# A change to a kernel

A Trainium2 kernel in Tile. Each change is traced through the code before it is run; then its result is given, and at the end why.

## The inputs

From the reference program:

~~~python
D_MODEL = 2048
BATCH = 1
SEQ = 512
DEPTH = 1
PLE_DIM = 256
A_HEADS = 16
A_KV_GROUPS = 4
A_REP = A_HEADS // A_KV_GROUPS
HEAD_DIM = 64
A_WIDTH = A_HEADS * HEAD_DIM
A_KV_WIDTH = A_KV_GROUPS * HEAD_DIM
CMP_LEN = 32
CMP_STRIDE = 16
CMP_RATIO = CMP_LEN // CMP_STRIDE
SEL_BLOCK = 64
SEL_TOP_N = 16
WINDOW = 512
Q_BLOCK = 128
FORCE_BONUS = 1000.0
B_WIDTH = D_MODEL // 2
B_GROUPS = 8
B_GROUP_DIM = B_WIDTH // B_GROUPS
B_CHUNK = 128
N_BRANCHES = 2
NEG = -1e30
EPS = 1e-6
IN_SPLITS = [A_WIDTH,
             6 * A_KV_WIDTH,
             3 * A_HEADS,
             A_WIDTH,
             2 * B_WIDTH,
             B_WIDTH,
             N_BRANCHES * D_MODEL]
IN_WIDTH = int(sum(IN_SPLITS))
SPLIT_IDX = [int(c) for c in np.cumsum(IN_SPLITS)[:-1]]
kernel_name = "hybrid_nsa_gmlp_gated_block"
_drawn_inputs = setup_inputs
def setup_inputs(seed: int = 0) -> dict:
    key = jax.random.key(seed)
    ks = jax.random.split(key, 24)
    f32 = jnp.float32
    nrm = lambda k, shape, sc: jax.random.normal(k, shape, f32) * sc
    L = DEPTH
    return {
        "x": nrm(ks[0], (BATCH, SEQ, D_MODEL), 1.0),
        "p": nrm(ks[1], (DEPTH, BATCH, SEQ, PLE_DIM), 1.0),
        "norm_g": 1.0 + nrm(ks[2], (L, D_MODEL), 0.05),
        "w_in": nrm(ks[3], (L, D_MODEL, IN_WIDTH), D_MODEL ** -0.5),
        "cmp_pe_k": nrm(ks[4], (L, CMP_LEN, HEAD_DIM), 0.1),
        "cmp_w1_k": nrm(ks[5], (L, CMP_LEN, HEAD_DIM, HEAD_DIM), (CMP_LEN * HEAD_DIM) ** -0.5),
        "cmp_w2_k": nrm(ks[6], (L, HEAD_DIM, HEAD_DIM), HEAD_DIM ** -0.5),
        "cmp_pe_v": nrm(ks[7], (L, CMP_LEN, HEAD_DIM), 0.1),
        "cmp_w1_v": nrm(ks[8], (L, CMP_LEN, HEAD_DIM, HEAD_DIM), (CMP_LEN * HEAD_DIM) ** -0.5),
        "cmp_w2_v": nrm(ks[9], (L, HEAD_DIM, HEAD_DIM), HEAD_DIM ** -0.5),
        "ln_v_g": 1.0 + nrm(ks[10], (L, B_WIDTH), 0.05),
        "ln_v_b": nrm(ks[11], (L, B_WIDTH), 0.02),
        "sgu_w": nrm(ks[12], (L, B_GROUPS, B_CHUNK, B_CHUNK), B_CHUNK ** -0.5),
        "sgu_b": 1.0 + nrm(ks[13], (L, B_GROUPS, B_CHUNK), 0.05),
        "w_up_a": nrm(ks[14], (L, A_WIDTH, D_MODEL), A_WIDTH ** -0.5),
        "w_up_b": nrm(ks[15], (L, B_WIDTH, D_MODEL), B_WIDTH ** -0.5),
        "w_out": nrm(ks[16], (L, D_MODEL, D_MODEL), D_MODEL ** -0.5),
        "w_ple": nrm(ks[17], (L, PLE_DIM, D_MODEL), PLE_DIM ** -0.5),
        "w_ple_gate": nrm(ks[18], (L, D_MODEL, D_MODEL), D_MODEL ** -0.5),
        "final_g": 1.0 + nrm(ks[19], (D_MODEL,), 0.05),
    }
def setup_inputs(seed=0):
    import zlib
    import numpy as np
    out = dict(_drawn_inputs(seed))
    spreads = {}
    factors = {'norm_g': 2.693,
     'cmp_pe_k': 8.0,
     'cmp_w1_k': 4.451,
     'cmp_w2_k': 4.421,
     'cmp_pe_v': 21.044,
     'ln_v_g': 8.0,
     'ln_v_b': 33.621,
     'sgu_b': 6.026}
    for name, (base, spread) in spreads.items():
        noise = np.random.default_rng([zlib.crc32(name.encode()), seed]).standard_normal(out[name].shape)
        drawn = base * np.exp(spread * noise) if base else spread * noise
        out[name] = __import__('jax').numpy.asarray(drawn.astype(out[name].dtype))
    for name, factor in factors.items():
        out[name] = (out[name] * factor).astype(out[name].dtype)
    return out
~~~

## The kernel

This version passes the check below. Parts that the changes do not touch are left out, as marked.

~~~python
import math
from collections import deque
from contextlib import ExitStack
from functools import partial
import numpy as np
import concourse.bass as bass
import concourse.tile as tile
from concourse import mybir
from concourse._compat import with_exitstack
from concourse.masks import make_identity
F32 = mybir.dt.float32
F32R = mybir.dt.float32r
# ... lines 13 to 17 left out
P = 128
S = 512
D = 2048
TT = S // P
KT = D // P
HEADS = 16
GROUPS = 4
HD = 64
NCMP = 32
EPS = 1e-6
MASKED = -3.0e32
C_Q, C_KV, C_G, C_ZA, C_UV, C_ZB, C_M = 0, 1024, 2560, 2608, 3632, 5680, 6704
SLOPE = [float(v) for v in np.power(
    np.float32(2.0), -8.0 * np.arange(1, HEADS + 1, dtype=np.float32) / HEADS).astype(np.float32)]
class Job:
    def __init__(self, name, kind, w, c0, cols, kt, act, evac, banks=None, tail=0, c2=None,
                 pairs=("15", "63", "7", "24"), after=None, made=None, order=None):
        self.name, self.kind, self.w, self.c0, self.cols, self.kt = name, kind, w, c0, cols, kt
        self.pairs, self.after, self.made, self.order = pairs, after, made, order
# ... lines 37 to 48 left out
def products(job):
    return [(p, j) for pair in job.pairs for j in range(job.kt // 4) for p in pair]
# ... lines 51 to 53 left out
def kernel_body(ctx: ExitStack, tc: tile.TileContext, x, p, norm_g, w_in,
# ... lines 55 to 59 left out
    norm_g, w_in, ln_g, ln_b, sgu_w, sgu_b = norm_g[0], w_in[0], ln_g[0], ln_b[0], sgu_w[0], sgu_b[0]
# ... lines 61 to 64 left out
    stream = ctx.enter_context(tc.tile_pool(name="stream", bufs=3))
    acts = ctx.enter_context(tc.tile_pool(name="acts", bufs=1))
    psum = ctx.enter_context(tc.tile_pool(name="psum", bufs=2, space=PSUM))
    def bank(kind, name):
        return psum.tile([P, 512], F32, tag=kind, name=name)
# ... lines 70 to 83 left out
    actp = ctx.enter_context(tc.tile_pool(name="actp", bufs=1, side="right"))
# ... lines 85 to 111 left out
    def high(hi, src, scale=None):
# ... lines 113 to 116 left out
    def low(hi, lo, src, scale=None):
# ... lines 118 to 122 left out
    def split(hi, lo, src, scale=None, later=False):
        high(hi, src, scale)
        if later:
            deferred.append(lambda: low(hi, lo, src, scale))
        else:
            low(hi, lo, src, scale)
    lo_t, hi_t = slice(0, 256), slice(256, 512)
    jobs, subs, loads = [], [], []
    background = deque()
    rings = {"raw": 3, "b11": 4, "b12": 4, "more": 4}
    ring_loads = {tag: [] for tag in rings}
    last_sub, before = [], []
    def add_load(tag, src, n, cols):
        r = ring_loads[tag]
        before.append(r[-rings[tag]] if len(r) >= rings[tag] else None)
        r.append(len(loads))
        loads.append((tag, src, n, cols))
        last_sub.append(None)
        return len(loads) - 1
    def weights(job, k, n, c0):
        if job.order:
            k = job.order[k]
        return job.w[k * P:(k + n) * P, c0:c0 + job.cols].rearrange("(k p) c -> p k c", p=P)
    def add_job(job):
        jobs.append(job)
        if job.kind == "S":
# ... lines 149 to 158 stand in the diff
            for pair in job.pairs:
                for j in range(half // 2):
                    for p in pair:
                        for tag in NEEDS[p]:
                            tag = job.b(p) if tag is None else tag
                            if (tag, j) not in ld:
                                r, c = rows[tag[:3]]
                                ld[tag, j] = add_load(tag if r == 0 else "raw",
# ... lines 167 to 172 left out
        first = 0
# ... lines 174 to 180 left out
    raw, parts = {}, {}
    state = {"loads": 0, "sum": 0, "high": 0, "low": 0, "ahead": 0, "more": 1, "pops": 2, "due": 0}
    def load_to(i):
        while state["loads"] <= min(i, len(loads) - 1):
            tag, src, n, cols = loads[state["loads"]]
            if tag == "raw":
                t = stream.tile([P, n, cols], F32, tag="raw", name="raw")
# ... lines 188 to 201 left out
    quad = {}
    def open_quad(*names):
        for name in names:
            st = quad["x" + name] = ExitStack()
            quad[name] = st.enter_context(tc.tile_pool(name="quad_" + name, bufs=1))
    def close_quad(*names):
        for name in names:
            quad.pop("x" + name).close()
            del quad[name]
    def sum_to(i):
# ... lines 212 to 218 stand in the diff
                       "7": ("b11", "b12", "b11"), "4": ("b12", "b21", "b12")}[p]
            nc.vector.tensor_tensor(out=b[o], in0=b[x], in1=b[y], op=ALU.subtract)
# ... lines 221 to 227 stand in the diff
    def split_to(i, more=1):
        while state["high"] < len(subs):
            h = state["high"]
            job, k, n, ld = subs[h]
            if h > (i if job.kind == "S" else i + more):
                break
            sum_to(h)
            if job.kind == "S":
# ... lines 236 to 245 left out
        while state["low"] <= min(i, len(subs) - 1):
            job, k, n, ld = subs[state["low"]]
# ... lines 248 to 264 left out
    def gemm():
        si = 0
        for job in jobs:
            if job.kind == "S":
                sets = {}
                quad["spare"] = "g"
                half = job.kt // 2
# ... lines 272 to 380 left out
        def f(ps):
            st = [stream.tile([P, S], F32R, tag=tag, name="kw" + tag, bufs=n) for tag, n in (("hi", 4), ("lo", 3))]
            split(*st, ps)
            store_keys(st, 1, a)
        return f
    mix = {}
    def mtile(tag, shape, dtype, name):
        return mix["pool"].tile(shape, dtype, tag=tag, name=name, bufs=2 if tag == "v" else 1)
    def evac_vw(ps):
        w = {}
        def part(t):
            def f():
                o = (quad["pool"].tile([P, GROUPS, 2 * HD], F32R, tag="hs", name="vw", bufs=3) if t > 1 else
                     mtile("v", [P, GROUPS, 2 * HD], F32R, "vw"))
                if t == 2:
                    w["g"] = mtile("g1", [P, TT, 48], F32, "gates")
                split(o[:, :, 0:HD], o[:, :, HD:], ps[t][:, :256].rearrange("p (g d) -> p g d", g=GROUPS), later=True)
                nc.scalar.activation(w["g"][:, t], ps[t][:, 256:304], AF.Tanh, scale=0.5)
                deferred.append(lambda: nc.gpsimd.dma_start(v_dram[:, 1, t], o))
            return f
# ... lines 401 to 411 stand in the diff
                h = 2 * ft + hh
                sc = 0.125 / SLOPE[h]
                if ft == 0:
                    q = quad["pool"].tile([P, S], F32R, tag="hs", name="q", bufs=3) if hh else mtile("g0", [P, S], F32R, "q")
                elif ft == 1:
                    q = stream.tile([P, S], F32R, tag="hi", name="q", bufs=4)
                else:
                    q = new_q(h)
# ... lines 420 to 454 left out
    dram = ctx.enter_context(tc.tile_pool(name="dram", bufs=1, space=bass.MemoryType.DRAM))
    spill = dram.tile([S, D], F32, name="spill")
    ob_dram = dram.tile([P, 2, 8, S], F32R, name="ob_d")
    s3_dram = dram.tile([P, 2, 8, 256], F32R, name="s3_d")
    x12_dram = dram.tile([P, 2, 8, 256], F32R, name="x12_d")
# ... lines 460 to 472 stand in the diff
        def f(ps):
            o = pl_in["out"][:, cg]
            for t in ((0, 1, 2, 3), (2, 3, 0, 1))[cg % 4 == 2]:
                if "dddd dddd aaaa adad".split()[cg][t] == "a":
                    nc.scalar.copy(o[:, t], ps[t])
                else:
                    nc.vector.tensor_copy(o[:, t], ps[t])
# ... lines 480 to 482 left out
    for cg in range(4):
        job = Job(f"pl{cg}", "N", w_ple, 512 * cg, 512, 2, lambda k: (pl_in["h"][:, k], pl_in["l"][:, k]),
                  evac_ple(cg), (xs, ys)[cg % 2])
# ... lines 486 to 498 left out
    def block(t, c):
        return slice(t * P, t * P + P), slice(c, c + 512)
    def later(f):
        deferred.append(lambda: deferred.append(f))
    def part_act(p, k, t):
# ... lines 504 to 507 left out
        if p == "7":
# ... lines 509 to 515 stand in the diff
                tag, pool, bufs = {"1": ("s1", quad["pool"], 2), "5": ("hi", stream, 4), "6": ("lo", stream, 3)}[p]
                keep[p] = [pool.tile([P, 512], F32, tag=tag, name="keep" + p, bufs=bufs) for _ in range(2)]
                for t in range(2):
                    nc.scalar.copy(keep[p][t], ps[t])
            elif p in "372":
                other, row, c = {"3": ("6", 0, 512), "7": ("5", 2, 512), "2": ("1", 0, 0)}[p]
                for t in range(2):
                    o = place(row + t, c) if place else keep[other][t]
                    if minus and c:
# ... lines 525 to 527 left out
                        nc.vector.tensor_tensor(out=o, in0=ps[t], in1=keep[other][t], op=ALU.add)
                    later(lambda o=o, t=t: final(row + t, c, o, o))
# ... lines 530 to 536 stand in the diff
    def final_vn(t, c, o, src):
        nc.scalar.activation(o, src, AF.Gelu_apprx_tanh)
        def rest():
            nc.vector.bn_stats(bst[:, t, c // 512], o)
            nc.gpsimd.dma_start(vn_dram[block(t, c)], o)
        later(rest)
    def final_zb(t, c, o, src):
        g = mix["pool"].tile([P, 512], F32, tag="v", name="g", bufs=2)
        nc.scalar.activation(g, src, AF.Tanh, scale=0.5)
# ... lines 546 to 550 left out
    def block_job(n, w, c, evac, kt=KT, act=part_act, **kw):
        add_job(Job(n, "S", w, c, 512, kt, act, evac, tuple(turns[0]), **kw))
        turns.rotate(-1)
# ... lines 554 to 561 left out
    for n, c, final in (("u", C_UV, final_u), ("vn", C_UV + 1024, final_vn), ("zb", C_ZB, final_zb)):
# ... lines 563 to 571 left out
        return (oa_slot[p][:, i, k, t * P:t * P + P] for i in range(2))
    gate_dram = [dram.tile([S, D], F32, name=f"gate{n}") for n in range(2)]
# ... lines 574 to 580 stand in the diff
            for q in range(2):
                for i, a in enumerate((act_h, act_l)):
                    nc.gpsimd.dma_start(a(slice(4 * q, 4 * q + 4), hi_t), x12_dram[:, i, 4 * q:4 * q + 4])
        elif j == 3 and p in "56":
            nc.gpsimd.dma_start(*((ob_h, key_dram[0]) if p == "5" else (ob_l, key_dram[1])))
        elif (p, j) == ("2", 0):
            first_places()
        elif (p, j) == ("4", 0):
# ... lines 589 to 605 stand in the diff
    up_tiles = {}
    def nothing():
        pass
# ... lines 609 to 617 stand in the diff
                                       op0=ALU.add, op1=ALU.mult)
    def final_ub(i):
        def f(t, c, o, src):
            cg = i + c // 256
            gated(o, 1, cg, t, src)
            later(lambda: nc.gpsimd.dma_start(y_dram[block(t, 512 * cg)], o))
        return f
    def place_ua(i):
# ... lines 626 to 632 stand in the diff
        def f(t, c, o, src):
            cg = i + c // 256
            gated(o, 0, cg, t, src)
            later(lambda: nc.gpsimd.dma_start(o, y_dram[block(t, 512 * cg)], accum_op=ALU.add))
# ... lines 637 to 653 stand in the diff
        add_job(Job(name, "S", w, 0, 512, 8, act, evac, banks, made=made,
                    after=lambda p, j: after_up.get((name, p, j), nothing)()))
    made = make("ub", w_up_b)
    for i in range(2):
        up_job(f"ub{i}", w_up_b, made(i), ob_act, evac_quad(final_ub(i), minus=True), ("sto", "tos")[i])
    made = make("ua", w_up_a)
    for i in range(2):
        up_job(f"ua{i}", w_up_a, made(i), oa_act, evac_quad(final_ua(i), place_ua(i), minus=True), ("ost", "sto")[i])
# ... lines 662 to 672 left out
    for cg in range(2):
# ... lines 674 to 690 left out
        nc.scalar.activation(o, src, AF.Tanh, scale=0.5)
    def place_sg(t, c):
        cg = 2 if c else 1
        if cg not in sg_tiles:
            sg_tiles[cg] = place("h3" if c else "h2", F32)
# ... lines 696 to 702 left out
    waiting = [lambda: final_weigh(2, TT - 1)]
    def evac_last(ps, t):
# ... lines 705 to 724 left out
        def put(cg):
            c = slice(512 * cg, 512 * cg + 512)
            rows, o = out[t * P:t * P + P, c], x2_tiles[cg][:, t]
# ... lines 728 to 736 left out
        for cg in (0, 1, 2):
# ... lines 738 to 758 left out
    def parts_later(hi, lo, src, then=None):
# ... lines 760 to 763 left out
        def first():
            high(hi, src)
            deferred.append(second)
        deferred.append(first)
    def new_sum():
        return quad["pool"].tile([P, 2, 256], F32, tag="s1", name="sum", bufs=2)
# ... lines 770 to 799 left out
    def s4_chunk(c, new_sum=new_sum):
        k1, k2 = slice(2 * c, 2 * c + 2), slice(2 * c + 8, 2 * c + 10)
        w = {}
        def first():
            o = w["o"] = new_sum()
            sub(o, act_h(k2, lo_t), sum_part("6", k1, lo_t))
            sub(o, o, sum_part("6", k1, hi_t))
# ... lines 807 to 812 left out
    with tc.tile_pool(name="xin", bufs=4, side="right") as xin:
# ... lines 814 to 879 left out
        for cg in range(4):
# ... lines 881 to 894 left out
    def new_s4(q, dtype=F32R):
        t = s4p.tile([P, 4, S], dtype, tag=f"s4{q}", name=f"s4{q}")
        return t
    open_quad("pool", "b12", "b11")
    ph_mix = ExitStack()
    mix["pool"] = ph_mix.enter_context(tc.tile_pool(name="mix", bufs=1))
# ... lines 901 to 918 left out
    def sgu_items():
        w = {}
        def load():
            w["bn"] = quad["pool"].tile([8, P], F32, tag="s1", name="bn", bufs=2)
# ... lines 923 to 926 left out
            t = w["tri"] = mtile("w", [P, P], F32, "tri")
# ... lines 928 to 933 stand in the diff
            deferred.append(lambda: nc.vector.tensor_copy(sgu_bt, b[:, :8]))
        def mask(hf):
            def f():
                b = bank("g", "ps_w")
                for j in range(4):
                    nc.tensor.transpose(b[:, j * P:j * P + P], w["wn"][hf][:, j], ident)
                def store():
                    o = mtile(f"g{hf}", [P, 4, P], F32, "ws")
                    nc.vector.tensor_tensor(out=o, in0=b.rearrange("p (g t) -> p g t", g=4),
                                            in1=w["tri"].unsqueeze(1).to_broadcast([P, 4, P]), op=ALU.mult)
                    nc.gpsimd.dma_start(ws_dram[:, 4 * hf:4 * hf + 4], o)
                deferred.append(store)
# ... lines 946 to 950 left out
            def f():
                t[n, c] = mtile("v", [P, 8, HD], F32, "w1r")
                src = (w1_k, w1_v)[n].rearrange("l d e -> (l d) e").rearrange("(m p) e -> p m e", p=P)
                nc.gpsimd.dma_start(t[n, c], src[:, 8 * c:8 * c + 8])
            return f
        def parts(n, c):
            def f():
                st = [mtile(f"g{i}", [P, 8, HD], F32R, "w1p") for i in range(2)]
                def store():
                    for i, o in enumerate(st):
                        nc.gpsimd.dma_start(w1_dram[:, :, i, c, n], o)
                parts_later(*st, t[n, c], store)
# ... lines 963 to 971 left out
            def f():
                c = 512 + P * i if i < 4 else P * (i - 4)
                t[i] = mtile("v", [P, TT, P], F32, "kv")
                if i >= 4:
                    nc.gpsimd.dma_start(t[i], kv_dram[:, c:c + P].rearrange("(t p) c -> p t c", p=P))
                    return
                for h in range(2):
                    for r in range(2):
                        nc.gpsimd.dma_start(t[i][:, 2 * h + r].rearrange("p (e d) -> p e d", e=2), kv_dram[
                            256 * h:256 * h + 256, c + HD * r:c + HD * r + HD].rearrange("(p e) d -> p e d", e=2))
# ... lines 982 to 1000 left out
            def f():
                t["v", a] = mtile("v", [P, 2, 256], F32, "vs")
                nc.gpsimd.dma_start(t["v", a], kv_dram[256 * a:256 * a + 256, 256:512].rearrange("(t p) c -> p t c", p=P))
            return f
        def values_parts(i):
            def f():
                o = mtile(f"g{i % 2}", [P, GROUPS, 2 * HD], F32R, "vsp")
                split(o[:, :, 0:HD], o[:, :, HD:], t["v", i // 2][:, i % 2].rearrange("p (g d) -> p g d", g=GROUPS), later=True)
                deferred.append(lambda: nc.gpsimd.dma_start(v_dram[:, 0, i], o))
# ... lines 1010 to 1034 left out
    def chain_items():
# ... lines 1036 to 1042 left out
            def f():
                if o == 0:
                    t["hid"] = [bank("g", f"ps_hid{i}")[:, :260] for i in range(2)]
                th, tl, w = t.pop(o)
                for c in range(2):
                    b = t["hid"][c]
                    nc.tensor.matmul(b, w[:, 0, c], th, start=o == 0, stop=False)
                    nc.tensor.matmul(b, w[:, 0, c], tl, start=False, stop=False)
                    nc.tensor.matmul(b, w[:, 1, c], th, start=False, stop=o == 7)
                if o < 7:
                    load(o + 1)
            return f
        def first():
            t["h0"] = mtile("g0", [P, 260], F32, "h0")
            nc.scalar.copy(t["h0"], t["hid"][0])
            t["w2"] = mtile("g1", [P, 2, HD], F32, "w2")
            for n, w2 in enumerate((w2_k, w2_v)):
                for i in range(2):
                    nc.gpsimd.dma_start(t["w2"][64 * n:64 * n + 64, i], w2)
# ... lines 1062 to 1068 left out
        def third():
            nc.scalar.activation(t["y"][:, 1], t["y"][:, 0], AF.Tanh, scale=0.5)
# ... lines 1071 to 1077 left out
        def fifth():
            h, w2, (lo_r, up_r) = t["h"], t["w2"], halves
            b = t["kc"] = bank("g", "ps_kc")
            nc.tensor.matmul(b[:, :128], w2[lo_r].rearrange("e i f -> e (i f)"), h[lo_r, :, 0], start=True, stop=True)
            b = t["vc"] = bank("g", "ps_vc")
            for g in range(GROUPS):
                nc.tensor.matmul(b[:, g * HD:g * HD + HD], h[up_r, g].rearrange("e r n -> e (r n)"), w2[up_r, 0],
                                 start=True, stop=True)
        def sixth():
            o = mtile("g0", [P, 2, GROUPS, NCMP], F32R, "kcp")
# ... lines 1088 to 1095 stand in the diff
        return items + [first, nothing, second, third, nothing, fourth, nothing, fifth, nothing, sixth]
    pe_items, kv_items = conv_items()
    background.extend(sgu_items() + w1_items() + pe_items)
    state["pops"] = 1
    finish("kv")
    background.extend(kv_items)
    finish("u")
    background.extend(chain_items())
# ... lines 1104 to 1112 left out
    held = {}
    def group(g):
        w = {}
        cols = slice(g * P, g * P + P)
        def grab(name, src, tag, bufs):
            w[name] = mix["pool"].tile([P, TT, P], F32, tag=tag, name="mix_" + name, bufs=bufs)
            nc.gpsimd.dma_start(w[name], src[:, cols].rearrange("(t p) c -> p t c", p=P))
        def first():
# ... lines 1121 to 1128 stand in the diff
            v = w["v"]
            for t in range(TT):
                nc.scalar.activation(v[:, t], v[:, t], AF.Identity, bias=shift[:, t:t + 1], scale=sd[:, t:t + 1])
            def affine():
                for i, op in enumerate((ALU.mult, ALU.add)):
                    nc.vector.tensor_tensor(out=v, in0=v, in1=w["ln"][:, i].unsqueeze(1).to_broadcast([P, TT, P]), op=op)
# ... lines 1135 to 1137 left out
        def spatial():
            if g < 4:
                held["a"] = bank(quad["spare"], "ps_sv")
# ... lines 1141 to 1143 left out
            def gate():
                u, z = (w[n].rearrange("p t c -> p (t c)") for n in "uz")
# ... lines 1146 to 1151 stand in the diff
            b = held["ab"[g < 4]]
# ... lines 1153 to 1163 stand in the diff
        w = {}
        def sums():
            f2, o = (mix["pool"].tile([P, S], F32, tag=tag, name="sob") for tag in ("g1", "g0"))
# ... lines 1167 to 1177 left out
        def part(pq):
            def f():
                o = w["o"][pq]
                h = mix["pool"].tile([P, S], F32R, tag="v", name="sobh", bufs=2)
                high(h, o)
# ... lines 1183 to 1190 stand in the diff
    items = []
    for g in range(4):
        items += group(g) + [nothing] + group(g + 4) + halves_sums(g)
    background.extend(items)
    state["pops"] = 1.16
    def first_places():
# ... lines 1197 to 1218 stand in the diff
        nc.gpsimd.affine_select(out=b0, in_=b0, pattern=[[-1, S]], compare_op=ALU.is_ge, fill=MASKED,
                                base=384, channel_multiplier=1)
        nc.gpsimd.iota(c0, pattern=[[-P, TT], [16, NCMP]], base=31, channel_multiplier=-1,
                       allow_small_or_imprecise_dtypes=True)
        nc.gpsimd.affine_select(out=c0, in_=c0, pattern=[[P, TT], [-16, NCMP]], compare_op=ALU.is_ge, fill=MASKED,
                                base=-31, channel_multiplier=1)
        nc.gpsimd.memset(cm, 1.0)
        nc.gpsimd.affine_select(out=cm, in_=cm, pattern=[[-16, NCMP]], compare_op=ALU.is_ge, fill=0.0,
                                base=-31, channel_multiplier=1)
    def last_places():
# ... lines 1229 to 1248 stand in the diff
    prob, obank, oc_t, pct_t = {}, {}, {}, {}
    def scores(s):
# ... lines 1251 to 1254 left out
        st = att.tile([P, 2, 2, 2], F32, tag="st", name="st", bufs=6)
# ... lines 1256 to 1315 left out
    def values(s, bi):
# ... lines 1317 to 1323 left out
        for e, (j, k) in enumerate(bl[bi]):
            w = vt[:, br[j], k, g]
            first = br[j] == 0 and bi == 0 and e == 0
# ... lines 1327 to 1331 left out
    def fold(ft, hf):
# ... lines 1333 to 1340 left out
        def add():
# ... lines 1342 to 1344 left out
            if gated:
# ... lines 1346 to 1353 stand in the diff
            flush()
        b = bank("s", "ps_c")
        for r in range(4):
            for j in range(2):
                nc.tensor.matmul(b, kcp[:, j, 96 - 32 * r:224 - 32 * r], qs[4 * g + r],
                                 start=r == 0 and j == 0, stop=r == 3 and j == 1)
        t = att.tile([P, S], F32, tag="ct", name="ct")
# ... lines 1361 to 1398 left out
    def cmp_values(ft):
        b = bank("s", "ps_c")
        nc.tensor.matmul(b, vcb[:, ft % 2], pct_t["p"], start=True, stop=True)
        t = att.tile([P, S], F32, tag="oc", name="oc")
        nc.scalar.copy(t, b)
        oc_t[ft] = t
    def load_ob(g):
        k = slice(2 * g, 2 * g + 2)
# ... lines 1407 to 1413 stand in the diff
        o, src = made_adds[i]
# ... lines 1415 to 1420 stand in the diff
        f(0)
    n = len(slots)
    credit, per_period = 0.0, (phase_b_units - 27 - 11) / (n + 3)
    for s in range(n + 3):
        events = []
# ... lines 1426 to 1433 left out
        if s < n:
            if ft % 2 == 1 and ft < 7 and j == 3:
                events.append((cmp_keys, (ft + 1) // 2))
            if ft % 2 == 1 and ft < 7 and j == 5:
                events.append((cmp_scores, (ft + 1) // 2))
            if ft % 2 == 0 and ft > 0 and j in (1, 2, 4):
                events.append(({1: cmp_softmax, 2: cmp_weigh, 4: cmp_transpose}[j], ft // 2))
            if j == (3 if ft % 2 else 5):
# ... lines 1442 to 1449 stand in the diff
            if e[0] not in off_pe:
# ... lines 1451 to 1457 left out
    ph_ab.close()
    ph_pre.close()
    open_quad("pool", "more")
    tmp_pool.update(p=quad["pool"], tag="s1", n=2)
    xp = ctx.enter_context(tc.tile_pool(name="xp", bufs=1, side="right"))
    def new_x(dtype=F32):
        t = xp.tile([P, 4, S], dtype, tag="x", name="x")
# ... lines 1465 to 1480 stand in the diff
        new_slot(p, tag)
    def oa_chunk(c):
        f1, f2 = o_row(c), o_row(c + 4)
        w = {}
        def put(src, q, scale=0.5):
            split(oa_slot[q][:, 0, c], oa_slot[q][:, 1, c], src, scale, later=True)
        def sums(i, x, y, op):
            nc.vector.tensor_tensor(out=w["t"][:, i], in0=x, in1=y, op=op)
        def sums_56():
            t = w["t"] = quad["more"].tile([P, 4, 256], F32, tag="oas", name="oas", bufs=2)
# ... lines 1491 to 1497 left out
            def f():
                put(w["t"][:, i], a)
                put(w["t"][:, i + 1], b, scale)
# ... lines 1501 to 1511 left out
    def turn_items(cg, banks):
        def turn(j):
            def f():
                if j == 0:
                    for i in "hl":
                        new_part(i, cg)
                pair = [bank(banks[i], "ps_m") for i in range(2)]
                for i, b in enumerate(pair):
                    for t in range(TT):
                        c = (j + i) * P
                        nc.tensor.transpose(b[:, t * P:t * P + P], a_tiles[cg][:, t, c:c + P], ident)
                for i, b in enumerate(pair):
                    k = 4 * cg + j + i
                    split(act_h(k), act_l(k), b, 0.5, later=True)
            return f
        return [turn(0), nothing, turn(2), nothing]
# ... lines 1528 to 1535 stand in the diff
    background.extend(lambda c=c: oa_rest(c) for c in range(4))
# ... lines 1537 to 1548 stand in the diff
    while background:
        fill(1)
    sums_of["3"] = [new_s4(q) for q in range(2)]
    for c in range(4):
        background.extend(sum_chunk(c))
# ... lines 1554 to 1561 left out
    def turn_x2(cg, banks, dest, n, third=None):
        for j in (0, 2):
            pair = [bank(banks[i], "ps_x2") for i in range(2)]
# ... lines 1565 to 1574 left out
        def f(k, pair):
            o, hi, lo = places()
            for i, b in enumerate(pair):
                nc.scalar.copy(o[:, i], b[:, hi_t])
            def store():
                for i, t in enumerate((hi, lo)):
                    nc.gpsimd.dma_start(s3x_dram[:, i, k], t)
            def subtract():
                for i, b in enumerate(pair):
                    sub(o[:, i], b[:, lo_t], o[:, i])
                parts_later(hi, lo, o, store)
            deferred.append(subtract)
# ... lines 1587 to 1592 left out
        return [stream.tile([P, 2, 256], dt, tag=tag, name="third", bufs=n)
                for dt, tag, n in ((F32, "lo", 3), (F32R, "hi", 4), (F32R, "lo", 3))]
# ... lines 1595 to 1678 left out
    background.extend(lambda t=t: final_add(0, t) for t in range(TT))
# ... lines 1680 to 1693 left out
        nc.gpsimd.dma_start(fg, bass.AP(tensor=final_g.tensor, offset=final_g.offset, ap=[[0, P], [1, D]]))
    def load_tiles():
        x2_tiles[3] = place("h2", F32)
        for t in range(TT):
            nc.gpsimd.dma_start(x2_tiles[3][:, t], x2_dram[block(t, 1536)])
    background.extend(lambda t=t: final_add(2, t) for t in range(TT))
    background.extend([nothing, load_last])
    background.extend(lambda t=t: final_add(1, t) for t in range(TT))
    background.extend([nothing, nothing, load_tiles])
    background.extend(lambda cg=cg: final_weigh(cg, TT - 1) for cg in range(2))
# ... lines 1704 to 1723 left out
~~~

## The check

Each version is built for the chip and then run in the instruction-level simulator with its race detector on. The run must end, and the outputs must be finite and agree with the reference within bounds. A version can fail by a data race, a semaphore race, a deadlock, NaN or inf, wrong values, a read of memory that it has not written, or a refusal by the build. The simulator fills memory that was never written with NaN and refuses most reads of bytes that still belong to an earlier tile. Tile gives a tile its slot at its first write; tiles of one tag take their slots in the order in which the code first writes them, while other ready work may be reordered; a deadlock over slots is found when the kernel is built. The race detector takes semaphore waits and drains, with what follows from them, as order. Queue order serves between TensorE's matmuls and transposes, except in the row-tile case below; on another engine it does not order a compute instruction's write after an earlier compute instruction's read, whatever the distance. It also counts as data races, when nothing orders them, two engines on one PSUM bank and 32-partition quadrant, reads included; two matmuls from different row tiles of one tiling mode into one bank and quadrant; and two Pool instructions in which different Q7 cores both read or both write the same 16 partitions, the cores being counted from each operand's start partition. A wait on an engine's compute instruction covers its earlier compute instructions. Most reads of SBUF or PSUM bytes last written under another tensor's name are refused, padding included.

## Change 1, to the kernel above

~~~diff
--- before.py
+++ after.py
@@ -149,10 +149,14 @@
             half, c2 = job.kt // 2, job.c2
             ld = {}
             if job.made:
-                for i, (p, j) in enumerate(products(job)):
-                    src = job.made(p, j).rearrange("(k p) c -> p k c", p=P)
-                    ld[p, j] = add_load("more" if i % 2 else "raw", src, 2, job.cols)
-                    last_sub[ld[p, j]] = len(subs)
+                for pair, names in zip(job.pairs, (("11", "t"), ("22",), ("7",), ("21",))):
+                    for j in range(half // 2):
+                        for n in names:
+                            src = job.made(n, j).rearrange("(k p) c -> p k c", p=P)
+                            ld[n, j] = add_load("more" if n in "t7" else "raw", src, 2, job.cols)
+                for p, j in products(job):
+                    for n in {"3": ("22",), "4": ("21", "t"), "1": ("11",), "7": ("7",)}.get(p, ()):
+                        last_sub[ld[n, j]] = len(subs)
                     subs.append((job, p, j, ld))
                 return
             rows = {"b11": (0, job.c0), "b12": (0, c2), "b22": (half, c2), "b21": (half, job.c0)}
@@ -212,7 +216,12 @@
         while state["sum"] <= min(i, len(subs) - 1):
             job, p, j, ld = subs[state["sum"]]
             state["sum"] += 1
-            if job.kind != "S" or job.made or p not in "5674":
+            if job.kind != "S" or p not in "5674":
+                continue
+            if job.made:
+                if p in "64":
+                    t = raw[ld["t", j]]
+                    nc.vector.tensor_tensor(out=t, in0=t, in1=raw[ld["22" if p == "6" else "21", j]], op=ALU.add)
                 continue
             b = {tag[:3]: raw[ld[tag, j]] for tag in ("b11", "b12") + (p in "64") * (job.b(p),)}
             o, x, y = {"5": ("b12", "b12", "b11"), "6": ("b12", "b22", "b12"),
@@ -221,7 +230,7 @@
     def source(i):
         job, k, n, ld = subs[i]
         if job.made:
-            return raw[ld[k, n]]
+            return raw[ld[{"1": "11", "3": "22", "7": "7", "2": "21"}.get(k, "t"), n]]
         if job.kind == "S":
             return raw[ld[{"1": "b11", "5": "b12", "6": "b12", "7": "b11", "4": "b12"}.get(k) or job.b(k), n]]
         return raw[ld[0]][:, k - ld[1]:k - ld[1] + n]
@@ -401,11 +410,11 @@
         def last():
             g = w["g"]
             nc.vector.tensor_scalar(out=g, in0=g, scalar1=1.0, scalar2=0.5, op0=ALU.add, op1=ALU.mult)
-            nc.gpsimd.dma_start(gates_dram, g)
+            nc.gpsimd.dma_start(kvg_dram[:, 512:704], g.rearrange("p t c -> p (t c)"))
         background.extend([part(t) for t in (2, 3, 0, 1)] + [last])
     qs, pre = {}, {}
     def new_q(h):
-        return pre["q"].tile([P, S], F32R, tag=f"qs{h % 6}", name=f"qs{h}")
+        return pre["qs"][:, h % 6]
     def evac_q(ft):
         def f(ps):
             for hh in range(2):
@@ -460,13 +469,15 @@
     kv_dram = dram.tile([S, 1024], F32, name="kv_d")
     key_dram = [dram.tile([P, 8, S], F32R, name=f"key{i}_d") for i in range(2)]
     v_dram = dram.tile([P, 2, TT, GROUPS, 2 * HD], F32R, name="v_d")
-    gates_dram = dram.tile([P, TT, 48], F32, name="gates_d")
+    kvg_dram = dram.tile([P, 704], F32, name="kvg_d")
+    def places_of(t):
+        return (t[:, 0:256].rearrange("p (i g n) -> p i g n", i=2, g=GROUPS), t[:, 256:512].rearrange("p (g d) -> p g d", g=GROUPS),
+                t[:, 512:704].rearrange("p (t c) -> p t c", t=TT))
     q_dram = dram.tile([P, 4, S], F32R, name="q_d")
     w1_dram = dram.tile([P, 8, 2, 2, 2, HD], F32R, name="w1_d")
     tok_dram = dram.tile([P, 8, 2, 260], F32R, name="tok_d")
-    kc_dram = dram.tile([P, 2, GROUPS, NCMP], F32R, name="kc_d")
-    vc_dram = dram.tile([P, GROUPS * HD], F32, name="vc_d")
-    sob_dram = {p: dram.tile([P, 2, 4, 256], F32R, name=f"sob{p}_d") for p in "5637"}
+    sob_dram = {pq: dram.tile([P, 2, 2, 4, 256], F32R, name=f"sob{pq}_d") for pq in ("56", "37")}
+    ln_dram = dram.tile([P, 2, 1024], F32, name="ln_d")
     y_dram = dram.tile([S, D], F32, name="y_d")
     ws_dram = dram.tile([P, 8, P], F32, name="ws_d")
     def evac_ple(cg):
@@ -509,7 +520,7 @@
             sl = slice(t * P + 256, t * P + 256 + P)
             return act_h(k, sl), act_l(k, sl)
         return sum_part(p, k, sl), sum_part(p, k, slice(t * P + 256, t * P + 256 + P))
-    def evac_quad(final, place=None, tiles=True, minus=False):
+    def evac_quad(final, place=None, tiles=True, minus=False, c21=None):
         keep = {}
         def e(p, ps):
             if p in "156":
@@ -530,7 +541,9 @@
             else:
                 for t in range(2):
                     o = place(2 + t, 0) if place else None
-                    if tiles and not place:
+                    if c21:
+                        o = c21(t)
+                    elif tiles and not place:
                         o = stream.tile([P, 512], F32, tag="hi", name="c21", bufs=4)
                     final(2 + t, 0, o, ps[t])
         return e
@@ -574,7 +587,7 @@
     def final_gate(n, c0):
         def f(t, c, o, src):
             nc.scalar.activation(o, src, AF.Tanh, scale=0.5)
-            nc.gpsimd.dma_start(gate_dram[n][block(t, c0 + c)], o)
+            nc.scalar.dma_start(gate_dram[n][block(t, c0 + c)], o)
         return f
     def after_last(p, j):
         if j == 3 and p == "7":
@@ -589,17 +602,11 @@
             masks()
         elif (p, j) == ("4", 2):
             last_places()
-    granule = []
-    def after_m(q):
-        def f(p, j):
-            granule.append(0)
-            if len(granule) % 7 == 4:
-                nc.scalar.dma_start(*made_copies[len(granule) // 7])
-            if q == 3:
-                after_last(p, j)
-        return f
+    def last_c21(t):
+        return pre["vt"][:, 0, t].rearrange("p g c -> p (g c)").bitcast(F32)
     for q, (c, n) in enumerate(((0, 0), (0, 1), (1024, 0), (1024, 1))):
-        block_job(f"m{q}", w_in, C_M + D * n + c, evac_quad(final_gate(n, c)), after=after_m(q))
+        block_job(f"m{q}", w_in, C_M + D * n + c, evac_quad(final_gate(n, c), c21=last_c21 if q == 3 else None),
+                  after=after_last if q == 3 else None)
     for s in "z0 q2 q3 z1 q4 q5 z2 q6 q7 z3 z4 z5 z6 z7".split():
         (q_job if s[0] == "q" else z_job)(int(s[1]))
     phase_b_units = 16 * 14
@@ -609,9 +616,10 @@
     def place(tag, dtype):
         return actp.tile([P, 4, S], dtype, tag=tag, name="p_" + tag)
     gate_tiles = {}
-    def load_gate(n, cg, t):
+    def load_gate(n, cg, t, rows=(0, 4)):
         gate_tiles[n, cg] = t
-        nc.gpsimd.dma_start(t, gate_dram[n][:, 512 * cg:512 * cg + 512].rearrange("(t p) c -> p t c", p=P))
+        a, b = rows
+        nc.gpsimd.dma_start(t[:, a:b], gate_dram[n][P * a:P * b, 512 * cg:512 * cg + 512].rearrange("(t p) c -> p t c", p=P))
     a_tiles = {}
     def gated(o, n, cg, t, src):
         nc.vector.scalar_tensor_tensor(out=o, in0=gate_tiles[n, cg][:, t], scalar=1.0, in1=src,
@@ -626,7 +634,7 @@
         def f(t, c):
             cg = i + c // 256
             if cg not in a_tiles:
-                a_tiles[cg] = new_x() if cg == 2 else new_s4(cg % 3, F32)
+                a_tiles[cg] = new_x() if cg > 1 else new_s4(cg, F32)
             return a_tiles[cg][:, t]
         return f
     def final_ua(i):
@@ -637,17 +645,17 @@
         return f
     made_copies, made_adds = [], []
     def make(name, w):
-        m = {(p, j): dram.tile([256, 1024], F32, name=f"{name}{p}{j}_d") for p in "5674" for j in range(2)}
+        m = {(n, j): dram.tile([256, 1024], F32, name=f"{name}{n}{j}_d") for n in "t7" for j in range(2)}
         def part(i, j):
-            r, c = {11: (0, 0), 12: (0, 1024), 21: (512, 0), 22: (512, 1024)}[i]
+            r, c = {"11": (0, 0), "12": (0, 1024), "21": (512, 0), "22": (512, 1024)}[i]
             return w[r + 256 * j:r + 256 * j + 256, c:c + 1024]
-        for p, i, q in (("5", 11, 12), ("6", 22, "5"), ("7", 22, 12), ("4", 21, "6")):
+        for n, i in (("t", "11"), ("7", "22")):
             for j in range(2):
-                made_copies.append((m[p, j], part(i, j)))
-                made_adds.append((m[p, j], part(q, j) if q == 12 else m[q, j]))
+                made_copies.append((m[n, j], part(i, j)))
+                made_adds.append((m[n, j], part("12", j)))
         def src(i):
             c = slice(512 * i, 512 * i + 512)
-            return lambda p, j: (m[p, j] if p in "5674" else part({"1": 11, "3": 22, "2": 21}[p], j))[:, c]
+            return lambda n, j: (m[n, j] if n in "t7" else part(n, j))[:, c]
         return src
     after_up = {}
     def up_job(name, w, made, act, evac, banks):
@@ -928,6 +936,8 @@
             nc.gpsimd.memset(t, 1.0)
             nc.gpsimd.affine_select(out=t, in_=t, pattern=[[1, P]], compare_op=ALU.is_ge, fill=0.0,
                                     base=0, channel_multiplier=-1)
+            for i, src in enumerate((ln_g, ln_b)):
+                nc.gpsimd.dma_start(ln_dram[:, i], bass.AP(tensor=src.tensor, offset=src.offset, ap=[[0, P], [1, 1024]]))
         def bias():
             b = bank("g", "ps_b")
             nc.tensor.transpose(b[:, :8], w["bn"], ident[:8, :8])
@@ -1088,8 +1098,8 @@
             v = mtile("g1", [P, GROUPS * HD], F32, "vcp")
             split(o[:, 0], o[:, 1], t["kc"][:, :128].rearrange("p (g n) -> p g n", g=GROUPS))
             nc.vector.tensor_copy(v, t["vc"][:, :256])
-            nc.gpsimd.dma_start(kc_dram, o)
-            nc.gpsimd.dma_start(vc_dram, v)
+            nc.gpsimd.dma_start(kvg_dram[:, 0:256], o.rearrange("p i g n -> p (i g n)").bitcast(F32))
+            nc.gpsimd.dma_start(kvg_dram[:, 256:512], v)
         items = [lambda: load(0), nothing, nothing]
         for o in range(8):
             items += [step(o), nothing, nothing]
@@ -1121,8 +1131,7 @@
             grab("v", vn_dram, "v", 2)
             grab("u", u_dram, "g0", 1)
             w["ln"] = mix["pool"].tile([P, 2, P], F32, tag="g1", name="ln")
-            for i, src in enumerate((ln_g, ln_b)):
-                nc.gpsimd.dma_start(w["ln"][:, i], bass.AP(tensor=src.tensor, offset=src.offset + P * g, ap=[[0, P], [1, P]]))
+            nc.gpsimd.dma_start(w["ln"], ln_dram[:, :, cols])
             w["w"] = mix["pool"].tile([P, P], F32, tag="w", name="mix_w")
             nc.gpsimd.dma_start(w["w"], ws_dram[:, g])
         def norm():
@@ -1146,6 +1155,7 @@
                 nc.vector.scalar_tensor_tensor(out=u, in0=b, scalar=sgu_bt[:, g:g + 1], in1=u, op0=ALU.add, op1=ALU.mult)
                 nc.vector.tensor_tensor(out=u, in0=u, in1=z, op=ALU.mult)
             deferred.append(gate)
+            nc.scalar.dma_start(*made_copies[2 * (g % 4) + g // 4])
         def turn():
             if g < 4:
                 held["b"] = bank(quad["spare"], "ps_ob")
@@ -1153,11 +1163,15 @@
             for t in range(TT):
                 nc.tensor.transpose(b[:, t * P:t * P + P], w["u"][:, t], ident)
             def store():
-                n = 256 if g < 4 else S
-                h, l = (mix["pool"].tile([P, n], F32R, tag="v", name="ob" + n_, bufs=2) for n_ in "hl")
-                split(h, l, b[:, :n], 0.5)
+                if g < 4:
+                    o = mix["pool"].tile([P, 2, 256], F32R, tag="v", name="ob", bufs=2)
+                    split(o[:, 0], o[:, 1], b[:, :256], 0.5)
+                    nc.gpsimd.dma_start(ob_dram[:, :, g, :256], o)
+                    return
+                h, l = (mix["pool"].tile([P, S], F32R, tag="v", name="ob" + n_, bufs=2) for n_ in "hl")
+                split(h, l, b, 0.5)
                 for i, o in enumerate((h, l)):
-                    nc.gpsimd.dma_start(ob_dram[:, i, g, :n], o)
+                    nc.gpsimd.dma_start(ob_dram[:, i, g], o)
             deferred.append(store)
         return [first, nothing, nothing, norm, nothing, second, nothing, spatial, nothing, nothing, turn]
     def halves_sums(g):
@@ -1183,8 +1197,7 @@
                 def second():
                     nc.vector.tensor_tensor(out=o.bitcast(F32R), in0=o, in1=h.bitcast(F32), op=ALU.subtract)
                     for i, t in enumerate((h, o.bitcast(F32R))):
-                        for n, p in enumerate(pq):
-                            nc.gpsimd.dma_start(sob_dram[p][:, i, g], t[:, 256 * n:256 * n + 256])
+                        nc.gpsimd.dma_start(sob_dram[pq][:, :, i, g], t.rearrange("p (n s) -> p n s", n=2))
                 deferred.append(second)
             return f
         return [nothing, sums, nothing, part("56"), part("37"), nothing]
@@ -1197,22 +1210,20 @@
         assert not background
         ph_mix.close()
         close_quad("b11")
-        pool = pre["q"] = ph_pre.enter_context(tc.tile_pool(name="pre", bufs=1, side="right"))
-        for h in range(4):
-            qs[h] = new_q(h)
-            nc.gpsimd.dma_start(qs[h], q_dram[:, h])
-        kc_h = pre["kc_h"] = pool.tile([P, GROUPS, NCMP], F32R, name="kc_h")
-        kc_l = pre["kc_l"] = pool.tile([P, GROUPS, NCMP], F32R, name="kc_l")
-        vc = pre["vc"] = pool.tile([P, GROUPS, HD], F32, name="vc")
-        gates = pre["gates"] = pool.tile([P, TT, 48], F32, name="gates")
-        for o, i in ((kc_h, kc_dram[:, 0]), (kc_l, kc_dram[:, 1]), (vc.rearrange("p g d -> p (g d)"), vc_dram),
-                     (gates, gates_dram)):
-            nc.gpsimd.dma_start(o, i)
+        pool = ph_pre.enter_context(tc.tile_pool(name="pre", bufs=1, side="right"))
+        pre["qs"] = pool.tile([P, 6, S], F32R, name="qs")
+        qs.update((h, new_q(h)) for h in range(4))
+        nc.gpsimd.dma_start(pre["qs"][:, 0:4], q_dram)
+        kvg = pool.tile([P, 704], F32, name="kvg")
+        nc.gpsimd.dma_start(kvg, kvg_dram)
+        pre["kc"], pre["vc"], pre["gates"] = places_of(kvg)
+        pre["vcb"] = pool.tile([P, 2, P], F32, name="vcb")
         kcp = pre["kcp"] = pool.tile([P, 2, 224], F32R, name="kcp")
         b0 = pre["b0"] = pool.tile([P, S], F32, name="b0")
         c0 = pre["c0"] = pool.tile([P, TT, NCMP], F32, name="c0")
         cm = pre["cm"] = pool.tile([P, NCMP], F32, name="cm")
         nc.gpsimd.memset(kcp.bitcast(F32), 0.0)
+        nc.gpsimd.memset(pre["vcb"], 0.0)
     def masks():
         b0, c0, cm = pre["b0"], pre["c0"], pre["cm"]
         nc.gpsimd.iota(b0, pattern=[[1, S]], base=-384, channel_multiplier=-1, allow_small_or_imprecise_dtypes=True)
@@ -1229,20 +1240,17 @@
         close_quad("b12")
         pool = ph_pre.enter_context(tc.tile_pool(name="pre_v", bufs=1, side="right"))
         pre["vt"] = pool.tile([P, 2, TT, GROUPS, 2 * HD], F32R, name="vt")
-        nc.gpsimd.dma_start(pre["vt"], v_dram)
     ph_pre = ExitStack()
     finish("m3")
     for _ in range(4):
         flush()
     close_quad("pool")
     o32 = [new_s4(q, F32) for q in range(2)]
-    vt, kc_h, kc_l, vc, gates, kcp, b0, c0, cm = (pre[n] for n in "vt kc_h kc_l vc gates kcp b0 c0 cm".split())
+    vt, kc, vc, gates, kcp, vcb, b0, c0, cm = (pre[n] for n in "vt kc vc gates kcp vcb b0 c0 cm".split())
     fill(8)
     ph_b = ph_ab.enter_context(ExitStack())
     att = ph_b.enter_context(tc.tile_pool(name="att", bufs=1))
     tmp_pool.update(p=att, tag="zt", n=1)
-    vcb = att.tile([P, 2, P], F32, name="vcb")
-    nc.gpsimd.memset(vcb, 0.0)
     slots = []
     for ft in range(8):
         slots += [(ft, 3, (0,)), (ft, 3, (1,)), (ft, 2, (0,)), (ft, 2, (1,)), (ft, 1, (0, 1)), (ft, 0, (0, 1))]
@@ -1346,8 +1354,8 @@
                 nc.gpsimd.tensor_tensor(out=dst, in0=dst, in1=tf, op=ALU.mult)
         deferred.append(add)
     def cmp_keys(g):
-        for j, t in ((0, kc_h), (1, kc_l)):
-            nc.gpsimd.tensor_copy(kcp[:, j, 96:128], t[:, g].bitcast(F32))
+        for j in range(2):
+            nc.gpsimd.tensor_copy(kcp[:, j, 96:128], kc[:, j, g])
     def cmp_scores(g):
         for ft in (2 * g, 2 * g + 1):
             finish(f"q{ft}")
@@ -1407,7 +1415,7 @@
         for i, o in enumerate((ob_h, ob_l)):
             if g < 2:
                 nc.gpsimd.dma_start(o[:, k, lo_t], ob_dram[:, i, k, lo_t])
-                nc.gpsimd.dma_start(o[:, k, hi_t], sob_dram["5"][:, i, k])
+                nc.gpsimd.dma_start(o[:, k, hi_t], sob_dram["56"][:, 0, i, k])
             else:
                 nc.gpsimd.dma_start(o[:, k], ob_dram[:, i, k])
     def add_half(i):
@@ -1415,6 +1423,7 @@
         nc.gpsimd.dma_start(o, src, accum_op=ALU.add, max_dma_last_dim=4096)
     off_pe = (cmp_keys, cmp_weigh, weigh, load_ob, add_half)
     cmp_keys(0)
+    nc.gpsimd.dma_start(vt, v_dram)
     for f, u in zip((cmp_scores, cmp_softmax, cmp_weigh, cmp_transpose), (4, 3, 4, 8)):
         fill(u)
         flush()
@@ -1442,8 +1451,8 @@
                 events.append((cmp_values, ft))
             if ft % 2 == 1 and j == 5:
                 events.append((load_ob, ft // 2))
-            if s % 3 == 1:
-                events.append((add_half, s // 3))
+            if s % 6 == 1:
+                events.append((add_half, s // 6))
         events += tq[1:] + vq[1:]
         share = per_period / sum(e[0] not in off_pe for e in events)
         for e in events:
@@ -1465,16 +1474,25 @@
         return t
     def load_ob_sum(p, t):
         t = ob_slot[p] = t.rearrange("p a s -> p (a s)").rearrange("p (i k s) -> p i k s", i=2, k=4)
-        nc.gpsimd.dma_start(t, sob_dram[p])
+        nc.gpsimd.dma_start(t, sob_dram["56" if p in "56" else "37"][:, p in "67"])
     load_ob_sum("3", new_x(F32R))
     finish("za7")
     load_ob_sum("6", place("l3", F32R))
-    load_ob_sum("7", place("l1", F32R))
-    def ub_gates(i):
-        load_gate(1, i + 2, place("h3", F32))
-        load_gate(1, i, quad["more"].tile([P, TT, 512], F32, tag="gates", name="gates_b"))
-    ub_gates(0)
-    after_up["ub1", "5", 0] = lambda: ub_gates(1)
+    def gate_pieces(i, hooks):
+        def third(rows):
+            if not rows[0]:
+                gate_places["a"] = place("h3", F32)
+            load_gate(1, i + 2, gate_places["a"], rows)
+        def first(rows):
+            if not rows[0]:
+                gate_places["b"] = quad["more"].tile([P, TT, 512], F32, tag="gates", name="gates_b")
+            load_gate(1, i, gate_places["b"], rows)
+        for hook, f, rows in zip(hooks, (third, third, first, first), ((0, 2), (2, 4)) * 2):
+            after_up[hook] = partial(f, rows)
+    gate_places = {}
+    gate_pieces(0, [("ub0", *h) for h in (("5", 1), ("6", 0), ("3", 0), ("3", 1))])
+    gate_pieces(1, (("ub0", "2", 1), ("ub1", "1", 0), ("ub1", "1", 1), ("ub1", "6", 0)))
+    after_up["ub0", "5", 0] = lambda: load_ob_sum("7", place("l1", F32R))
     def new_slot(p, tag):
         oa_slot[p] = actp.tile([P, 2, 4, 256], F32R, tag=tag, name="oa" + p)
     for p, tag in zip("15637", ("h0", "l0", "h2", "l2", "h1")):
@@ -1528,8 +1546,7 @@
     gate_places = [o[:, 4 * n:4 * n + 4].bitcast(F32) for o in (ob_h, ob_l) for n in range(2)]
     for _ in range(3):
         flush()
-    for cg, t in zip((2, 0), gate_places):
-        load_gate(0, cg, t)
+    load_gate(0, 2, gate_places[0])
     new_slot("2", "l1")
     new_slot("4", "h3")
     state["pops"] = 1
@@ -1537,12 +1554,10 @@
     def other_rings():
         close_quad("more")
         open_quad("b12", "b11")
-    def later_gates():
-        for cg, t in zip((3, 1), gate_places[2:]):
-            load_gate(0, cg, t)
-    after_up["ua0", "7", 0] = later_gates
-    after_up["ua1", "5", 1] = lambda: background.extend(turn_items(0, "gg"))
-    after_up["ua1", "3", 1] = lambda: background.extend(turn_items(2, "gg"))
+    for hook, cg, t in ((("5", 1), 0, 1), (("7", 0), 3, 2), (("2", 1), 1, 3)):
+        after_up["ua0", *hook] = partial(load_gate, 0, cg, gate_places[t])
+    after_up["ua1", "5", 1] = lambda: background.extend(turn_items(2, "gg"))
+    after_up["ua1", "3", 1] = lambda: background.extend(turn_items(0, "gg"))
     after_up["ua1", "4", 0] = other_rings
     finish("ua1")
     background.extend(5 * [nothing] + turn_items(3, "gs") + [nothing] + turn_items(1, "gs"))
~~~

### Trace

1. Hunks in order.
 - `add_job`: a made job now loads ten tiles ("11", "t", "22", "7", "21" for j 0,1) into rings raw(3) and more(4), with `last_sub` set per name.
 - `sum_to`, `source`: `t` is added to in place on VectorE.
 - Gates, kc and vc share `kvg_dram` [P,704]. `new_q` slices one tile.
 - `sob_dram` is paired and `ln_dram` is new. `evac_quad` gains `c21`.
 - `final_gate` stores through the ScalarE queue. The `after_m` copies move to `spatial`.
 - `load_gate` takes rows. `place_ua` puts cg 3 in tag x.
 - `make` builds only t and 7. `ob_dram` stores are merged for g<4.
 - `first_places` and `last_places` are regrouped. The `vt` load and the `vcb` memset move.
 - `add_half` runs every sixth slot. Gate loads and the "7" slot load become hooks, and the turn order of cg 0 and 2 is swapped.

2. Made weights. kt=8 gives 14 subs: 1_0, 5_0, 1_1, 5_1, 6_0, 3_0, 6_1, 3_1, 7_0, 7_1, 2_0, 4_0, 2_1, 4_1. Old values were 5 = 11+12, 6 = 22+"5", 7 = 22+12, 4 = 21+"6". New: DRAM t = 11+12; at 6, `t += 22`; at 4, `t += 21`; 7 is unchanged. `source` gives 11, 22, 7, 21 for 1, 3, 7, 2 and t otherwise. The values are equal.

3. Is t overwritten before its last reader? t_0 is read at sub 1 and changed at sub 4, then read at 4 and changed at 11. `split_to` takes an "S" sub only up to i for both high and low, and `sum_to(h)` precedes high(h). The reads of sub 1 are traced before the add of sub 4, and Tile orders the write after the read.

4. Rings. Raw: 11_0, 11_1, 22_0, then 22_1 replaces 11_0 (last sub 0), 21_0 replaces 11_1 (last 2), and 21_1 replaces 22_0 (last 5, first use 12). The next job's 11_0 replaces 22_1 (last 7). In more, the next t_0 replaces t_0 (last 11, first use 15), and t_1 goes 13 to 17. 21 is marked at product 4, whose add reads it too. Every last use precedes the next first use by at least four subs. The rule that issues loads ahead is left out.

5. Does `other_rings` at ("ua1","4",0) close "more" under a live tile? Sub 13 reads t_1, which is in "more". Formerly sub 13 had odd index 13 and was also in "more", so the requirement on tracing its split before the close is the same one. The added VectorE write is traced before that split.

6. Copies and adds. `make` yields 4 pairs, twice, so 8. Groups run 0,4,1,5,2,6,3,7, and `2 * (g % 4) + g // 4` gives 0..7 once each. n = 48 slots; the `s % 6 == 1` line sits inside `if s < n`, so s = 1..43 gives 0..7. s = 49 is excluded. Each add follows its copy on the same DRAM tile, and "more" opens only after this loop, so t and 7 are read complete.

7. `kvg_dram`: kc 2·4·32 = 256, vc 256, gates 4·48 = 192, total 704. Three stores cover all columns, and `places_of` splits in the same order. `cmp_keys` copies fp32 bits to `kcp` as before. `q_dram` [P,4,S] fits `pre["qs"][:, 0:4]`. The bytes of one head slice are reused after six heads as the tags did, and accesses to one tile are tracked.

8. `ob_dram[:, :, g, :256]` takes [P,2,256] from `o`, and readers for g<2 take `lo_t` of k 0..3 only. `sob_dram[pq][:, :, i, g]` is [P,2,256], matching `t.rearrange`. The index `p in "67"` gives 1 for 6 and 7 and 0 for 3; a Python bool is an int. Group 5 reads index 0. `ln_dram` is stored in `load`, long before `group`, and `[:, :, cols]` is [P,2,128].

9. `last_c21`. `vt` is made at ("4",2), and the evacuation of product 4 comes after ("4",3), so the name exists. `vt[:, 0, t]` is 4·128 = 512 columns, as `ps[t]`. It is written by Tanh and read by the store DMA; then `nc.gpsimd.dma_start(vt, v_dram)` rewrites all of it, after `finish("m3")` and four flushes. Is an fp32 write into this F32R tile a fault? For the values it is not: matmuls read only what the later F32R DMA wrote. `vt` is not read before that DMA in a printed line; `values` runs in the slot loop.

10. Space in `pre`: qs 12288, kvg 2816, kcp 1792, b0 2048, c0 512, cm 128, vcb 1024 = 20608 bytes, against 19584 before. The 1024 leaves `att`. The closed b11 ring alone is 16384 and mix adds g0, g1 2048 each, v 4096, w 512, so 25088 bytes are freed. The full total cannot be formed, but this growth is small.

11. ub gates. cg 2 rows 0-1 load at 5_1 and rows 2-3 at 6_0; the first use is the evacuation of 3 after 3_1. cg 0 loads at 3_0 and 3_1, used by 2 and 4. Second round: "h3" is taken again at ub0 2_1. The last readers of the old tile are the twice-deferred finals of 7, evacuated after 7_1; 2_1 is the third product after. The old code retook "gates" at the third product after an evacuation with the same double deferral. "gates" is now retaken at ub1 1_1, the fourth. The "7" activations load at 5_0, before 7_0.

12. Name clash: `gate_places` is a dict used by the hooks and later rebound to a list. The last dict hook is ub1 6_0. The list is over ob_h and ob_l, and `new_slot("2", "l1")` there takes the slot of ub's 7, so ub1 must be finished. The `finish("ub1")` line is left out.

13. ua: cg 2 is preloaded; cg 0 at 5_1, cg 3 at 7_0, cg 1 at 2_1, all ahead of their finals. Tag x: cg 2 then cg 3. Turns of cg 2 enter at ua1 5_1 and pop during 6_0..3_1, before the evacuation of 3 first writes cg 3 in x. This mirrors the old cg 0 and cg 3 pair on s40. cg 0 is complete by then and is turned from 3_1 on.

14. Turning cg 2 earlier calls `new_part` for cg 2 during product 6. If its tags are h2 and l2, these hold oa slots 6 and 3, read until 3_1. Is that a cycle? The split into h2 waits for matmuls 6_1 and 3_1, and those need weight splits and banks s, t, o, not bank g or the new parts. The second turn waits for bank g, and x for that turn; none feeds 3_1. Other ready work may pass, so this would be a stall only. `new_part` is left out.

15. Weighing: values, shapes and coverage agree. The riskiest new accesses are the in-place t, closed by `sum_to(h)` with the high limit of i, and the swapped turn, where step 14 finds no cycle. Remaining risk lies in load lookahead and `new_part`, both unprinted; a slot deadlock would be the likeliest failure. The forecast is a pass.

Verdict before the run: it passes the check (chance of passing: 70 in 100).

### Result

The version deadlocked.

~~~text
DeadlockException: Deadlock detected!
Tile act_h2_10692 (needed by I-10704, InstActivation from kernel.py::116) is waiting for a slot of tag 'h2' of pool 'actp' (bufs=1); all of that tag's slots are held by oa6_9637.
Tile raw_10724 (needed by I-10725, InstDMACopy from kernel.py::194) is waiting for a slot of tag 'raw' (without tag= or offset=, a tile's tag is its name) of pool 'stream' (bufs=3); all of that tag's slots are held by raw_10558, raw_10606, raw_10670.
Tile ps_m_10742 (needed by I-10744, InstMatmult from kernel.py::1540) is waiting for a slot of tag 'g' of pool 'psum' (bufs=2); all of that tag's slots are held by ps_m_10694, ps_m_10695.
If the tiles on a line above must be live at the same time, raise bufs= for their tag or give some of them another tag.
  line 1735, in kernel: with tile.TileContext(nc) as tc:
~~~

## Why change 1 failed

Another version passed the same check. Against the failing version:

~~~diff
--- before.py
+++ after.py
@@ -603,7 +603,7 @@
         elif (p, j) == ("4", 2):
             last_places()
     def last_c21(t):
-        return pre["vt"][:, 0, t].rearrange("p g c -> p (g c)").bitcast(F32)
+        return pre["c21"][:, t]
     for q, (c, n) in enumerate(((0, 0), (0, 1), (1024, 0), (1024, 1))):
         block_job(f"m{q}", w_in, C_M + D * n + c, evac_quad(final_gate(n, c), c21=last_c21 if q == 3 else None),
                   after=after_last if q == 3 else None)
@@ -1238,15 +1238,17 @@
                                 base=-31, channel_multiplier=1)
     def last_places():
         close_quad("b12")
-        pool = ph_pre.enter_context(tc.tile_pool(name="pre_v", bufs=1, side="right"))
-        pre["vt"] = pool.tile([P, 2, TT, GROUPS, 2 * HD], F32R, name="vt")
-    ph_pre = ExitStack()
+        pool = ph_c21.enter_context(tc.tile_pool(name="pre_c", bufs=1, side="right"))
+        pre["c21"] = pool.tile([P, 2, S], F32, name="c21")
+    ph_pre, ph_c21 = ExitStack(), ExitStack()
     finish("m3")
     for _ in range(4):
         flush()
     close_quad("pool")
     o32 = [new_s4(q, F32) for q in range(2)]
-    vt, kc, vc, gates, kcp, vcb, b0, c0, cm = (pre[n] for n in "vt kc vc gates kcp vcb b0 c0 cm".split())
+    ph_c21.close()
+    vt = ph_pre.enter_context(tc.tile_pool(name="pre_v", bufs=1, side="right")).tile([P, 2, TT, GROUPS, 2 * HD], F32R, name="vt")
+    kc, vc, gates, kcp, vcb, b0, c0, cm = (pre[n] for n in "kc vc gates kcp vcb b0 c0 cm".split())
     fill(8)
     ph_b = ph_ab.enter_context(ExitStack())
     att = ph_b.enter_context(tc.tile_pool(name="att", bufs=1))
@@ -1495,7 +1497,7 @@
     after_up["ub0", "5", 0] = lambda: load_ob_sum("7", place("l1", F32R))
     def new_slot(p, tag):
         oa_slot[p] = actp.tile([P, 2, 4, 256], F32R, tag=tag, name="oa" + p)
-    for p, tag in zip("15637", ("h0", "l0", "h2", "l2", "h1")):
+    for p, tag in zip("15637", ("h2", "l2", "h0", "l0", "h1")):
         new_slot(p, tag)
     def oa_chunk(c):
         f1, f2 = o_row(c), o_row(c + 4)
~~~

The message's first line has `act_h2_10692` waiting for tag `h2` of `actp` (bufs=1), which `oa6_9637` still holds. `zip("15637", ("h0", "l0", "h2", "l2", "h1"))` gives products 1 and 5 the tags h0 and l0, and products 6 and 3 the tags h2 and l2.

The change swaps the hooks, so `("ua1", "5", 1)` now queues `turn_items(2, "gg")`. Its `new_part` asks for h2 right after products 1 and 5. The order from there is 6_0, 3_0, 6_1, 3_1, so oa6 is read until 6_1. The turn's split cannot write h2 before that. It therefore keeps both banks of tag `g` (`ps_m_10694`, `ps_m_10695`), and the transposes of `turn(2)` wait for a bank (I-10744). All three `raw` slots are also held, so the load I-10725 waits.

The edge that closes the ring is not named. Likely the matmuls of 6_1 stand behind the transposes of `turn(2)`, so oa6 is never released.

The repair's tuple `("h2", "l2", "h0", "l0", "h1")` gives h2 and l2 to products 1 and 5. These are finished when cg 2 is turned. h0 and l0 go to products 6 and 3, ahead of the cg 0 turn queued at `("ua1", "3", 1)`. That removes the demand for h2 ahead of its holder's last reader, which is the wait in the message's first line. The passing version also gives the `c21` tiles a pool of their own and makes `vt` later; the message names no tile or pool of that part. The deciding rule, one slot per tag until its last reader, comes from the message and from `bufs=1`.

On a chip. The build stops while the instructions are being ordered, so no program exists and nothing reaches a chip.

The trace in hindsight. Step 14 went wrong. It asked the right question, with the right tiles and tags, then closed it with "none feeds 3_1" and "Other ready work may pass, so this would be a stall only". It checked which data the matmuls 6_1 and 3_1 need, but not what stands before them. The message shows the split into h2, the transposes of `turn(2)` and a load into the full `raw` ring of 3 all waiting while oa6 is still held. That the work leading to 6_1 and 3_1 would pass them was assumed.

Step 13 also fell short. It matched the swap to the reuse of `x` for cg 2 and cg 3 and called it a mirror of the old pair on s40. It did not carry the swap to the `actp` tags. Before the change `turn_items(0, "gg")` came first, with products 1 and 5 in h0 and l0. The swap moved the turns but left `zip("15637", ("h0", "l0", "h2", "l2", "h1"))` as it was. That line, set against the hook at `("ua1", "5", 1)` and the tag h2 that step 14 itself supposed for cg 2, shows h2 asked for before 6_1 has read oa6.

Step 15 did name a slot deadlock as the likeliest failure, but it took over step 14's finding of no cycle and forecast a pass.

To carry over. When a change swaps the order in which tiles are turned, match each new tile's tag in a bufs=1 pool to its present holder, and check that the holder's last reader is issued before the new tile's first write. If that reader comes later, follow the banks and ring slots held meanwhile before calling it a stall.
